# A change to a kernel

A Trainium2 kernel in raw Bass. Each change is traced through the code before it is run; then its result is given, and at the end why.

## The inputs

From the reference program:

~~~python
D_MODEL = 2048
BATCH = 1
SEQ = 256
DEPTH = 1
HEAD_DIM = 64
D_MIX = D_MODEL
N_MIX_HEADS = D_MIX // HEAD_DIM
N_CONV_GROUPS = N_MIX_HEADS // 4
N_FOX_HEADS = (N_MIX_HEADS - N_CONV_GROUPS) // 2
N_NSA_HEADS = N_MIX_HEADS - N_CONV_GROUPS - N_FOX_HEADS
NSA_GROUP = 4
N_NSA_KV = N_NSA_HEADS // NSA_GROUP
D_FOX = N_FOX_HEADS * HEAD_DIM
D_NSA = N_NSA_HEADS * HEAD_DIM
D_NSA_KV = N_NSA_KV * HEAD_DIM
D_CONV = N_CONV_GROUPS * HEAD_DIM
IN_SPLITS = (D_FOX, D_FOX, D_FOX, N_FOX_HEADS,
             D_NSA, D_NSA_KV, D_NSA_KV, D_NSA_KV, D_NSA_KV, D_NSA_KV, D_NSA_KV, 3 * N_NSA_HEADS,
             D_CONV, D_CONV)
D_IN = sum(IN_SPLITS)
D_FF = 4 * D_MODEL
Q_BLOCK = 128
CMP_LEN = 32
CMP_STRIDE = 16
SEL_LEN = 64
N_SEL = 16
WINDOW = 512
CONV_WIDTH = 31
N_BUCKETS = 32
MAX_DISTANCE = 128
EPS = 1e-6
NEG = -1e30
BIG = 1e9
kernel_name = "hybrid_fox_nsa_conformer_adaln_trunk"
_drawn_inputs = setup_inputs
def setup_inputs(seed: int = 0) -> dict:
    key = jax.random.key(seed)
    ks = jax.random.split(key, 24)
    n = jax.random.normal
    f32 = jnp.float32
    L, Dh = CMP_LEN, HEAD_DIM
    return {
        "x": n(ks[0], (BATCH, SEQ, D_MODEL), f32),
        "c": n(ks[1], (BATCH, D_MODEL), f32),
        "w_mod": n(ks[2], (DEPTH, D_MODEL, 6 * D_MODEL), f32) * (0.5 * D_MODEL ** -0.5),
        "b_mod": n(ks[3], (DEPTH, 6 * D_MODEL), f32) * 0.02,
        "norm1_g": 1.0 + 0.05 * n(ks[4], (DEPTH, D_MODEL), f32),
        "w_in": n(ks[5], (DEPTH, D_MODEL, D_IN), f32) * D_MODEL ** -0.5,
        "b_f": jax.random.uniform(ks[6], (DEPTH, N_FOX_HEADS), f32, 3.0, 6.0),
        "w_cmp_k": n(ks[7], (DEPTH, L, Dh, Dh), f32) * (L * Dh) ** -0.5,
        "w_cmp_v": n(ks[8], (DEPTH, L, Dh, Dh), f32) * (L * Dh) ** -0.5,
        "pos_cmp": n(ks[9], (DEPTH, L, Dh), f32) * 0.5,
        "conv_w": n(ks[10], (DEPTH, CONV_WIDTH, D_CONV), f32) * CONV_WIDTH ** -0.5,
        "conv_b": n(ks[11], (DEPTH, D_CONV), f32) * 0.02,
        "conv_ln_g": 1.0 + 0.05 * n(ks[12], (DEPTH, D_CONV), f32),
        "conv_ln_b": n(ks[13], (DEPTH, D_CONV), f32) * 0.02,
        "w_out": n(ks[14], (DEPTH, D_MIX, D_MODEL), f32) * D_MIX ** -0.5,
        "norm2_g": 1.0 + 0.05 * n(ks[15], (DEPTH, D_MODEL), f32),
        "w_mlp1": n(ks[16], (DEPTH, D_MODEL, D_FF), f32) * D_MODEL ** -0.5,
        "w_mlp2": n(ks[17], (DEPTH, D_FF, D_MODEL), f32) * D_FF ** -0.5,
        "rel_bias": n(ks[18], (N_BUCKETS, N_NSA_HEADS), f32) * 0.5,
        "final_g": 1.0 + 0.05 * n(ks[19], (D_MODEL,), f32),
    }
def setup_inputs(seed=0):
    import zlib
    import numpy as np
    out = dict(_drawn_inputs(seed))
    spreads = {}
    factors = {'norm1_g': 6.885,
     'b_f': 4.004,
     'conv_b': 29.718,
     'conv_ln_g': 24.863,
     'conv_ln_b': 62.929,
     'rel_bias': 2.702,
     'norm2_g': 4.973,
     'pos_cmp': 3.029}
    for name, (base, spread) in spreads.items():
        noise = np.random.default_rng([zlib.crc32(name.encode()), seed]).standard_normal(out[name].shape)
        drawn = base * np.exp(spread * noise) if base else spread * noise
        out[name] = __import__('jax').numpy.asarray(drawn.astype(out[name].dtype))
    for name, factor in factors.items():
        out[name] = (out[name] * factor).astype(out[name].dtype)
    return out
~~~

## The kernel

This version passes the check below. Parts that the changes do not touch are left out, as marked.

~~~python
import math
from contextlib import ExitStack
import numpy as np
import concourse.bass as bass
from concourse import mybir
P = 128
D = 2048
S = 256
TT = S // P
KT = D // P
FF = 4 * D
HD = 64
NFOX = 12
NNSA = 12
NKV = 3
NCMP = 15
NCMP0 = 7
CMP_STRIDE = 16
CMP_LEN = 32
CONV_W = 31
CT = 4
D_CONV = CT * P
GW = 512
TAIL = 176
NB = 32
NEG = -1e30
EPS = 1e-6
QUARTERS = 4
HALVES = 8
N_IN = 11
G_OUT = N_IN
G_MLP = G_OUT + 4
N_GROUPS = G_MLP + 8 * QUARTERS
VCOLS = 2 * GW + TAIL
COL_F = 1152
COL_G = COL_F + NFOX
BPAD = 384
CONV_STEPS = CONV_W
assert CONV_W == 4 * (22 - 14) - 1
SUMS = 4 + 8
UNITS = 2 * N_IN
UNIT_HALVES = 4
HALF_K = KT // 2
SECTIONS = ["sh1", "sc1", "sh2", "g1", "sc2", "g2"]
SECTION_ACC = [0, 1, 0, 1, 0, 0]
MOD_FIRST = KT
MOD_AT = list(range(KT)) + list(range(20, 28))
MOD_IN = len(MOD_AT)
MOD_HEADS = [a for a in range(36) if a not in (9, 10, 11, 12, 13, 16)]
MOD_OUT = [4, 3, 3, 0]
assert MOD_FIRST + MOD_IN + len(MOD_HEADS) + sum(MOD_OUT) == 5 * KT
def view(ap, dims, shift=0):
    return bass.AP(ap.tensor, ap.offset + shift, [list(ap.ap[0])] + [list(d) for d in dims])
def build(nc, x_d, c_d, wmod_d, bmod_d, n1_d, n2_d, fg_d, main_d, tail_d, bf_d, wck_d, wcv_d, pos_d,
          convw_d, convb_d, lng_d, lnb_d, rel_d, onehot_d, out_d):
    f32, f32r = mybir.dt.float32, mybir.dt.float32r
    ALU, ACT, AX = mybir.AluOpType, mybir.ActivationFunctionType, mybir.AxisListType
    bias_scratch = nc.dram_tensor("bias_scratch", (NNSA, BPAD), f32, kind="Internal").ap()
    ctx = ExitStack()
    with ctx:
        def sb(name, shape, dt=f32, where=ctx):
            return where.enter_context(nc.sbuf_tensor(name, shape, dt))
        def sem(name):
            return ctx.enter_context(nc.semaphore(name))
        raw = [sb(f"raw{i}", [P, 4 * GW]) for i in range(4)]
        w_hi = [sb(f"w_hi{i}", [P, 2 * GW], f32r) for i in range(4)]
        w_lo = [sb(f"w_lo{i}", [P, 2 * GW], f32r) for i in range(4)]
        mod_raw = [sb(f"mod_raw{i}", [P, D]) for i in range(2)]
        acc = [sb(f"acc{i}", [P, D]) for i in range(2)]
        ident = sb("ident", [P, P])
        ones = sb("ones", [P, P])
        ones_conv = sb("ones_conv", [P, P])
        tri = sb("tri", [P, P])
        causal = sb("causal", [P, S])
        neg_id = sb("neg_id", [P, NFOX])
        neg_id_r = sb("neg_id_r", [P, NFOX], f32r)
        seen = sb("seen", [P, 1])
        c_col = sb("c_col", [P, KT])
        c_tmp = sb("c_tmp", [P, KT])
        c_act = sb("c_act", [P, KT])
        n1 = sb("n1", [P, KT])
        n2 = sb("n2", [P, KT])
        scale_h = sb("scale_h", [P, KT])
        shift_h = sb("shift_h", [P, KT])
        shift2 = sb("shift2", [P, KT])
        ssq = sb("ssq", [P, 3, TT, 4])
        mean_sq = sb("mean_sq", [P, TT])
        root = sb("root", [P, TT])
        rstd = sb("rstd", [P, TT])
        newton = sb("newton", [P, TT])
        bf_b = sb("bf_b", [P, NFOX])
        convw = sb("convw", [P, CT, CONV_W])
        convb = sb("convb", [P, CT])
        table = sb("table", [P, 3])
        lng = sb("lng", [P, CT])
        lnb = sb("lnb", [P, CT])
        pos_t = sb("pos_t", [P, CMP_LEN])
        rel_t = sb("rel_t", [NB, NNSA])
# ... lines 99 to 115 left out
        bias_p = sb("bias_p", [NNSA, BPAD], f32, phase)
        gap = sb("gap", [P, 24 * S + TT * VCOLS + CT * (CONV_W - 1 + S) + CT * S - (3 * D + S + BPAD)], f32, phase)
        xn_t = sb("xn_t", [P, KT, S], f32, phase)
        h_f = [sb(f"h_f{i}", [P, 2 * S], f32, phase) for i in range(2)]
# ... lines 120 to 122 left out
        val = sb("val", [P, TT, VCOLS], f32, phase)
        conv_in = sb("conv_in", [P, CT, CONV_W - 1 + S], f32, phase)
        conv_y = sb("conv_y", [P, CT, S], f32, phase)
        k_swap = sb("k_swap", [P, 3, S], f32, phase)
        score = [sb(f"score{i}", [P, 3 * P], f32, phase) for i in range(3)]
# ... lines 128 to 155 left out
        y_out = [raw[i] for i in range(4)]
        conv_p = [mix[:, i, 0:CT * S].rearrange("p (k t) -> p k t", k=CT) for i in range(TT)]
        p_cmp_t = z_t[:, 18:21, :]
        p_cmp = z_t[:, 0:3, :].rearrange("p k t -> p (k t)").rearrange("p (t h n) -> p t h n", t=TT, h=NNSA)
        s_cmp = z_t[:, 3:5, :].rearrange("p k t -> p (k t)")[:, 0:TT * NNSA * 16]\
            .rearrange("p (t h n) -> p t h n", t=TT, h=NNSA)
        var_b, root_b, inv_b, newton_b = (conv_in[:, i, 0:S] for i in range(4))
        pair = [ctx.enter_context(nc.psum_tensor(f"pair{i}", [P, 2 * GW], f32)) for i in range(2)]
        aux = [ctx.enter_context(nc.psum_tensor(f"aux{i}", [P, GW], f32)) for i in range(4)]
# ... lines 165 to 204 left out
        gate_row = sem("gate_row")
        conv_tap = sem("conv_tap")
        conv_sem = sem("conv_sem")
        ln_ps = sem("ln_ps")
        ln_root = sem("ln_root")
# ... lines 210 to 245 left out
        N_SMALL = 12
        def block_half(tensor, j, width):
            return tensor[(j // 2) % 4][:, (j % 2) * 2 * width:(j % 2 + 1) * 2 * width]
        def result_of(g, bank):
            by_feature = bank[:, :].rearrange("p (k t) -> p k t", k=4)
            if g == 0:
                return conv_in[:, :, CONV_W - 1:], by_feature
            if g == 1:
                return conv_y[:, :, :], by_feature
            if g < 8:
                return z_t[:, 4 * (g - 2):4 * (g - 1), :], by_feature
            at, width = {8: (2 * GW, TAIL), 9: (0, GW), 10: (GW, GW)}[g]
            return val[:, :, at:at + width], bank[:, :].rearrange("p (t n) -> p t n", t=TT)[:, :, 0:width]
        def final_part(i):
            return i // 2, slice(i % 2 * (D // 2), (i % 2 + 1) * (D // 2))
        QUERIES = (2, 3, 4)
        H_AT = [(9, 2), (9, 3), (10, 0), (10, 1)]
        block = ctx.enter_context(nc.Block())
        @block.sync
        def _(sp):
            def weights(g, q, source=None, tail=False):
                if isinstance(g, int) and g == 0:
                    sp.wait_ge(mod_step, MOD_FIRST - 4 + q + 2)
                else:
                    sp.wait_ge(lo_done, (g - 1) * 8 + 2 * q + 2)
                if source is None:
                    source = main_d[g * 4 + q, :, :]
                sp.dma_start(raw[q][:, 0:4 * (TAIL if tail else GW)], source).then_inc(raw_full[q], 16)
            def modulation(m, slot):
                if not (isinstance(m, int) and m < MOD_FIRST + 2):
                    sp.wait_ge(mod_step, m)
                sp.dma_start(mod_raw[slot][:, :], wmod_d[m, :, :]).then_inc(mod_full[slot], 16)
            for m in range(4):
                sp.dma_start(raw[m][:, :], wmod_d[m, :, :]).then_inc(raw_full[m], 16)
            def first_modulation(i):
                for r in range(4):
                    sp.wait_ge(mod_step, i * 4 + (r - 2))
                    sp.dma_start(raw[r][:, :], wmod_d[i * 4 + r, :, :]).then_inc(raw_full[r], 16)
            for tt in range(TT):
                sp.dma_start(x_a[:, tt, :], x_d[tt * P:(tt + 1) * P, :]).then_inc(x_in, 16)
            with sp.Fori(1, MOD_FIRST // 4) as i:
                first_modulation(i)
            m = MOD_FIRST
            for n in range(4 * N_IN):
                half, g = divmod(n // 2, N_IN)
                q = 2 * half + n % 2
                weights(n // 4, n % 4, tail_d[q, :, :] if g == 8 else main_d[g * 4 + q, :, :], g == 8)
                if n in MOD_AT:
                    modulation(m, m % 2)
                    m += 1
            for n in range(len(MOD_HEADS) + MOD_OUT[0]):
                modulation(m, m % 2)
                m += 1
                if n in (8, 12, 16, 20):
                    weights(G_OUT, n // 4 - 2)
            sp.wait_ge(mix_ready, 8)
            for tt in range(TT):
                sp.dma_start(x2[:, tt, :], x_d[tt * P:(tt + 1) * P, :]).then_inc(x2_in, 16)
            for i in range(1, 4):
                for q in range(4):
                    weights(G_OUT + i, q)
                    if q < MOD_OUT[i]:
                        modulation(m, m % 2)
                        m += 1
            def mlp_loads(q):
                for i in range(8):
                    for r in range(4):
                        weights(q * 8 + (G_MLP + i), r)
                        if i < 4 and r == 1:
                            modulation(q * 4 + (5 * KT + i), i % 2)
            mlp_loads(0)
            sp.wait_ge(evac_dve, 4)
            sp.dma_start(acc[1][:, :], fg_d.to_broadcast([P, D])).then_inc(fg_in, 16)
            with sp.Fori(1, QUARTERS) as q:
                mlp_loads(q)
            for i in range(4):
                tt, half = i // 2, i % 2
                sp.wait_ge(y_ok_act if i % 2 else y_ok, i // 2 + 1)
                sp.dma_start(out_d[tt * P:(tt + 1) * P, half * D // 2:(half + 1) * D // 2],
                             y_out[i][:, 0:D // 2]).then_inc(y_out_s, 16)
            sp.wait_ge(y_out_s, 4 * 16)
        @block.gpsimd
        def _(pool):
            n = 0
            def step(ins):
                nonlocal n
                ins.then_inc(pool_c, 1)
                n += 1
                pool.wait_ge(pool_c, n)
            step(nc.gpsimd.memset(ident[:, :], 0.0))
# ... lines 336 to 360 left out
        def _(act):
            A = nc.scalar.activation
            loads = [(c_col[:, :], c_d), (n1[:, :], n1_d), (n2[:, :], n2_d),
                     (rel_t[:, :], rel_d), (onehot[:, :], onehot_d),
                     (bf_b[:, :], bf_d.to_broadcast([P, NFOX])), (convw[:, :, :], convw_d),
                     (convb[:, :], convb_d), (lng[:, :], lng_d), (lnb[:, :], lnb_d),
                     (pos_t[0:HD, :], pos_d), (pos_t[HD:P, :], pos_d)]
            for dst, src in loads:
                act.dma_start(dst, src).then_inc(small_in, 16)
            assert len(loads) == N_SMALL
            act.wait_ge(small_in, 16 * N_SMALL)
            A(c_tmp[:, :], c_col[:, :], ACT.Sigmoid).then_inc(c_sig, 1)
            def sqrt_table(n):
                act.wait_ge(c_sig, 1)
                A(table[:, n:n + 1], c_tmp[:, 0:1], ACT.Sqrt)
# ... lines 376 to 385 left out
            for tt in range(TT):
                A(x_a[:, tt, :], x_a[:, tt, :], ACT.Copy, scale=rstd[:, tt:tt + 1]).then_inc(xn_ok, 1)
            act.wait_ge(bias_ps, 1)
            act.wait_ge(consts, 1)
            A(bias_p[:, P - 1:P - 1 + S], aux[3][0:NNSA, 0:S], ACT.Copy).then_inc(bias_row, 1)
            act.wait_ge(bias_row, 1)
            act.dma_start(bias_scratch[:, :], bias_p[:, :]).then_inc(bias_out, 16)
            for b in range(KT // 2):
                act.wait_ge(xt_ps, b + 1)
                A(xn_t[:, 2 * b:2 * b + 2, :], aux[b % 2][:, :].rearrange("p (k t) -> p k t", k=2),
                  ACT.Copy).then_inc(xt_ok, 1)
            def weight_hi(g, j, width=GW, first=False):
                act.wait_ge(raw_full[j // 2], (g + (1 + MOD_FIRST // 4)) * 16)
                if not (first and j < 4):
                    act.wait_ge(pe_half, g * 8 + j - 3)
                A(w_hi[j % 4][:, 0:2 * width], block_half(raw, j, width), ACT.Copy).then_inc(hi_done, 1)
            def scale_shift(b):
                if b >= 2:
                    act.wait_ge(h_ready, b - 1)
                for k in (2 * b, 2 * b + 1):
                    A(h_f[b % 2][:, (k % 2) * S:(k % 2 + 1) * S], xn_t[:, k, :], ACT.Identity,
                      bias=shift_h[:, k:k + 1], scale=scale_h[:, k:k + 1]).then_inc(h_ok, 1)
            for j in range(2):
                weight_hi(0, j, first=True)
            act.wait_ge(col_ok, 2)
            for b in range(HALF_K // 2):
                scale_shift(b)
                if b < 2:
                    weight_hi(0, 2 + b, first=True)
            def evacuate(g):
                act.wait_ge(pe_half, UNIT_HALVES * (g + 1))
                dst, src = result_of(g, pair[g % 2])
                A(dst, src, ACT.Copy, scale=HD ** -0.5 if g in QUERIES else 1.0).then_inc(evac_act, 1)
            act.wait_ge(bias_out, 16)
            for u in range(UNITS):
                for j in range(UNIT_HALVES):
                    if j == 2 and 1 <= u <= N_IN:
                        evacuate(u - 1)
                    if u == 13 and j == 3:
                        act.wait_ge(evac_add, 2)
                        A(conv_y[:, :, :], conv_y[:, :, :], ACT.Sigmoid).then_inc(conv_sig, 1)
                    tap = UNIT_HALVES * (u - 14) + j - 1
                    if tap >= 0:
                        act.wait_ge(conv_sem, max(1, tap - 1))
                        for ct in range(CT):
                            dst = conv_y[:, ct, :] if tap == 0 else conv_p[tap % 2][:, ct, :]
                            last = A(dst, conv_in[:, ct, tap:tap + S], ACT.Copy if tap else ACT.Identity,
                                     scale=convw[:, ct, tap:tap + 1], bias=0.0 if tap else convb[:, ct:ct + 1])
                        last.then_inc(conv_tap, 1)
                    if (u, j) in H_AT:
                        if (u, j) == H_AT[0]:
                            act.wait_ge(col_ok, 4)
                        scale_shift(HALF_K // 2 + H_AT.index((u, j)))
                    if u:
                        weight_hi(u // 2, u % 2 * UNIT_HALVES + j, TAIL if u % N_IN == 8 else GW)
                    if u == 21 and j == 0:
                        act.wait_ge(evac_add, 9)
                        A(gate[:, :, :], val[:, :, COL_G:COL_G + 3 * NNSA], ACT.Sigmoid)\
                            .then_inc(gate_ok, 1)
                        act.wait_ge(lf_in, 1)
                        A(lf[1][:, :, :], lf[1][:, :, :], ACT.Exp, scale=-1.0).then_inc(lf_exp, 1)
            act.wait_ge(pe_half, 8 * N_IN)
            act.wait_ge(bias_out, 16)
            diag = bass.AP(bias_scratch.tensor, bias_scratch.offset, [[1, P], [BPAD, NNSA], [1, S]])
            act.dma_start(bias_t[:, :, :], diag).then_inc(bias_in, 16)
            for h in range(2):
                act.dma_start(wck[h * HD:(h + 1) * HD, :, :], wck_d[h, :, :, :]).then_inc(cmp_w_in, 16)
                act.dma_start(wcv[h * HD:(h + 1) * HD, :, :], wcv_d[h, :, :, :]).then_inc(cmp_w_in, 16)
            def conv_norm(part):
                if part == 0:
                    act.wait_ge(ln_var, 1)
                    A(root_b, var_b, ACT.Sqrt).then_inc(ln_root, 1)
                else:
                    act.wait_ge(ln_y, 1)
                    A(conv_in[:, :, 0:S], conv_y[:, :, :], ACT.Sigmoid).then_inc(ln_sig, 1)
            def attend(a):
                if a < 36:
                    sign = 1.0 if a < NFOX else -1.0
                    act.wait_ge(s_biased, a + 1)
                    A(score[a % 3][:, 0:P], score[a % 3][:, 0:P], ACT.Exp, scale=sign,
                      bias=neg_max[:, 2 * a:2 * a + 1], accum_out=row_sum[:, 2 * a:2 * a + 1])
                    A(score[a % 3][:, P:3 * P], score[a % 3][:, P:3 * P], ACT.Exp, scale=sign,
                      bias=neg_max[:, 2 * a + 1:2 * a + 2], accum_out=row_sum[:, 2 * a + 1:2 * a + 2])\
                        .then_inc(p_ready, 1)
                b = a - 2
                if 0 <= b < 36:
                    act.wait_ge(t_ready, b + 1)
                    if b >= 2:
# ... lines 474 to 491 left out
            for b in range(8):
                if b < 6:
                    act.wait_ge(mt_ps, b + 1)
                    A(act_hi[:, 2 * b:2 * b + 2, :], aux[b % 2][:, :].rearrange("p (k t) -> p k t", k=2),
                      ACT.Copy).then_inc(mt_hi, 1)
                else:
                    if b == 6:
                        act.wait_ge(mt_ps, 6)
                    A(act_hi[:, 2 * b:2 * b + 2, :], conv_y[:, 2 * (b - 6):2 * (b - 6) + 2, :],
                      ACT.Copy).then_inc(mt_hi, 1)
            def squares(n, cg, sums, junk):
                act.wait_ge(x2_sum, sums)
                for tt in range(TT):
                    A(junk[tt][:, cg * GW:(cg + 1) * GW], x2[:, tt, cg * GW:(cg + 1) * GW], ACT.Square,
                      accum_out=ssq[:, n, tt, cg:cg + 1]).then_inc(act_sq, 1)
# ... lines 507 to 531 left out
            def mlp_quarter(q, first=False, final=False):
                for i in range(8):
                    g = q * 8 + (G_MLP + i)
                    for j in range(HALVES):
                        if j == 4 and 1 <= i <= 4:
                            act.wait_ge(pe_half, g * 8)
                            if not (first and i == 1):
                                act.wait_ge(u_ready, q * 4 + (i - 1))
                            A(relu[:, :], pair[i % 2][:, :], ACT.Relu).then_inc(evac_act, 1)
                        if j == 7 and final and i >= 5:
                            squares(2, i - 5, SUMS - 4 + (i - 4), mod_raw)
                        if j == 4 and final and i == 4:
                            act.wait_ge(pe_mod, 8)
                            for cg in range(4):
                                A(acc[0][:, cg * GW:(cg + 1) * GW], aux[cg][:, :], ACT.Copy)\
                                    .then_inc(gate_row, 1)
                        if not (first and i == 0 and j < 4):
                            weight_hi(g, j)
            mlp_quarter(0, first=True)
# ... lines 551 to 563 left out
        def _(pe):
            mm = nc.tensor.matmul
            def transposed_group(g, par, ready, reach, halves=HALVES, k0=0):
                for j in range(halves):
                    if ready is not None:
                        pe.wait_ge(ready, reach(j))
                    pe.wait_ge(lo_done, g * halves + (j + 1))
# ... lines 571 to 583 left out
            def straight_group(g, par, a_hi, a_lo, ready, reach, width=GW, halves=HALVES, k0=0):
                for j in range(halves):
                    if ready is not None:
                        pe.wait_ge(ready, reach(j))
                    pe.wait_ge(lo_done, g * halves + (j + 1))
# ... lines 589 to 600 left out
            def columns(a, bank, at, tiles=range(KT)):
                for k in tiles:
                    last = mm(bank[:, at + k:at + k + 1], acc[a][:, k * P:(k + 1) * P], ones[:, 0:1],
                              start=True, stop=True)
                last.then_inc(pe_mod, 1)
            def rows(a, banks):
                for cg in range(4):
                    last = mm(banks[cg], ones[:, :], acc[a][:, cg * GW:(cg + 1) * GW], start=True, stop=True)
                last.then_inc(pe_mod, 1)
# ... lines 610 to 627 left out
            def unit(u, par, half, group=straight_group, width=GW, ready=False):
                h_at = (h_ready, lambda j: half * UNIT_HALVES + j + 1) if ready else (None, None)
                extra = dict(halves=UNIT_HALVES, k0=half * HALF_K)
                if group is straight_group:
                    extra["width"] = width
                group(u, par, *([] if group is transposed_group else [act_hi, act_lo]), *h_at, **extra)
            unit(0, 0, 0, transposed_group, ready=True)
            unit(1, 1, 0, transposed_group)
# ... lines 636 to 639 left out
            for u in range(8, N_IN):
# ... lines 641 to 645 left out
                pe.wait_ge(evac_act, u - 1)
                unit(u, u % 2, 0, width=TAIL if u == 8 else GW)
            for u in (N_IN, N_IN + 1):
                pe.wait_ge(evac_act, u - 1)
# ... lines 650 to 669 left out
            def key_of(a, base):
                if a < NFOX:
                    return z_t[base:base + HD, 12 + a // 2, :]
                n = (a - NFOX) // NNSA * NKV + (a - NFOX) % NNSA // 4
                if n % 2 == a % 2:
                    return z_t[base:base + HD, 21 + n // 2, :]
                return k_swap[base:base + HD, n // 2, :]
# ... lines 677 to 695 left out
            def transposes(a):
                pe.wait_ge(p_ready, a + 1)
                if a == 0:
                    pe.wait_ge(evac_add, N_IN)
                if a >= 2:
                    pe.wait_ge(t_act, a - 1)
                for n in range(3):
                    last = nc.tensor.transpose(t_bank[a % 2][:, n * P:(n + 1) * P],
                                               score[a % 3][:, n * P:(n + 1) * P], ident[:, :])
                last.then_inc(t_ready, 1)
            def outputs(a):
                pe.wait_ge(t_act, a + 1)
                unit, r = a // 4, a % 4
                if r == 0 and unit >= 2:
                    pe.wait_ge(o_used, unit - 1)
                at = a * HD if a < NFOX else NFOX * HD + ((a - NFOX) // NNSA * NKV + (a - NFOX) % NNSA // 4) * HD
                out = [o_bank[unit % 2][:, (tt * 4 + r) * HD:(tt * 4 + r + 1) * HD] for tt in range(TT)]
                pt = prob_t[a % 2]
                mm(out[0], pt[:, 0:P], val[:, 0, at:at + HD], start=True, stop=True)
                mm(out[1], pt[:, P:2 * P], val[:, 0, at:at + HD], start=True, stop=False)
                mm(out[1], pt[:, 2 * P:3 * P], val[:, 1, at:at + HD], start=False, stop=True).then_inc(o_ready, 1)
            for a in range(36 + 3):
                if a == 2:
                    pe.wait_ge(conv_sem, CONV_STEPS)
                    for ct in range(CT):
                        last = mm(aux[3][:, 0:S], ones_conv[:, :], conv_y[:, ct, :], start=ct == 0,
                                  stop=ct == CT - 1)
                    last.then_inc(ln_ps, 1)
                if a == 5:
                    pe.wait_ge(ln_sq, 1)
                    for ct in range(CT):
                        last = mm(aux[3][:, S:2 * S], ones_conv[:, :], conv_in[:, ct, 0:S], start=ct == 0,
                                  stop=ct == CT - 1)
                    last.then_inc(ln_ps, 1)
                if a == 14:
# ... lines 731 to 804 left out
            for b in range(KT // 2):
                pe.wait_ge(xn_ok, TT + (TT if b < 4 else 2 * TT))
                if b >= 2:
                    pe.wait_ge(h_ok, 2 * (KT // 2 + b - 1))
# ... lines 809 to 814 left out
            def mlp_up(q):
                with pe.Fori(0, 2) as i:
                    for par in range(2):
                        pe.wait_ge(evac_dve, q * 4 + (3 + par))
                        pe.wait_ge(evac_act, q * 4 + i * 2 + (N_IN - 1 + par))
                        transposed_group(q * 8 + i * 2 + (G_MLP + par), (1 + par) % 2, h2_ready, lambda j: j + 1)
            def mlp_down(q, i, par):
                pe.wait_ge(evac_act, q * 4 + (N_IN + 3 + par))
                pe.wait_ge(evac_dve, q * 4 + i + 3)
                straight_group(q * 8 + i + (G_MLP + 4), (1 + par) % 2, u_hi, u_lo, u_ready,
                               lambda j: q * 4 + (j // 2 + 1))
# ... lines 826 to 836 left out
        def _(dve):
            v = nc.vector
            TS, TTn, STT = v.tensor_scalar, v.tensor_tensor, v.scalar_tensor_tensor
            chain = [0]
            def link(ins):
                ins.then_inc(dve_c, 1)
                chain[0] += 1
                dve.wait_ge(dve_c, chain[0])
            def weight_lo(g, j, width=GW):
                dve.wait_ge(hi_done, g * 8 + (j + 1))
                TTn(w_lo[j % 4][:, 0:2 * width], block_half(raw, j, width),
                    w_hi[j % 4][:, 0:2 * width].bitcast(f32), ALU.subtract).then_inc(lo_done, 1)
            def early_modulation(m, src, full, arrivals):
                half, section, n = m // KT, m // 8 % 2, m % 8
                dve.wait_ge(full, arrivals)
                if half == 0 and n == 0:
                    dve.wait_ge(acc_init[section], 16)
                out = acc[section][:, half * (D // 2):(half + 1) * (D // 2)]
                dve.wait_ge(mod_step, m + 1)
                STT(out, src[:, 0:D // 2], c_act[:, 2 * n:2 * n + 1], out, ALU.mult, ALU.add).then_inc(mod_mid, 1)
                dve.wait_ge(mod_mid, m + 1)
                STT(out, src[:, D // 2:D], c_act[:, 2 * n + 1:2 * n + 2], out, ALU.mult, ALU.add)\
                    .then_inc(mod_step, 1)
            def modulation(m, k, section, src, full, arrivals, first=False):
                dve.wait_ge(full, arrivals)
                if first:
                    dve.wait_ge(acc_init[section], 16)
                dve.wait_ge(mod_step, m + 1)
                out = acc[SECTION_ACC[section]][:, :]
                STT(out, src[:, :], c_act[:, bass.ds(k, 1)], out, ALU.mult, ALU.add).then_inc(mod_step, 1)
            def later_modulation(m):
                n = m - MOD_FIRST
                modulation(m, m % KT, m // KT, mod_raw[n % 2], mod_full[n % 2], 16 * (n // 2 + 1), m % KT == 0)
            def inverse_rms(n):
                dve.wait_ge(act_sq, 4 * TT * (n + 1))
                link(v.tensor_reduce(newton[:, :], ssq[:, n, :, :], AX.X, ALU.add))
                TS(mean_sq[:, :], newton[:, :], 1.0 / D, EPS, ALU.mult, ALU.add).then_inc(dve_ms, 1)
                dve.wait_ge(act_root, n + 1)
                link(v.reciprocal(rstd[:, :], root[:, :]))
                link(TTn(newton[:, :], rstd[:, :], rstd[:, :], ALU.mult))
                link(TTn(newton[:, :], newton[:, :], mean_sq[:, :], ALU.mult))
                link(TS(newton[:, :], newton[:, :], -0.5, 1.5, ALU.mult, ALU.add))
                TTn(rstd[:, :], rstd[:, :], newton[:, :], ALU.mult).then_inc(rstd_ok, 1)
            dve.wait_ge(c_sig, 1)
            TTn(c_act[:, :], c_tmp[:, :], c_col[:, :], ALU.mult).then_inc(mod_step, 1)
            for m in range(MOD_FIRST):
                if m == 10:
                    inverse_rms(0)
                early_modulation(m, raw[m % 4], raw_full[m % 4], 16 * (m // 4 + 1))
            first_tiles, last_tiles = slice(0, HALF_K), slice(HALF_K, KT)
            def scale_shift(tiles):
                shift, scale = (slice(at + tiles.start, at + tiles.stop) for at in (0, KT))
                v.tensor_copy(shift_h[:, tiles], aux[2][:, shift]).then_inc(col_ok, 1)
                STT(scale_h[:, tiles], aux[2][:, scale], 1.0, n1[:, tiles], ALU.add, ALU.mult).then_inc(col_ok, 1)
            for j in range(2):
                weight_lo(0, j)
            dve.wait_ge(pe_mod, 2)
            scale_shift(first_tiles)
            def split_h(n, source, ready, pairs=range(KT // 2)):
                for b in pairs:
                    dve.wait_ge(h_ok, KT * n + 2 * b + 2)
                    src = source[b % 2][:, :].rearrange("p (k t) -> p k t", k=2)
                    v.tensor_copy(act_hi[:, 2 * b:2 * b + 2, :], src).then_inc(h_hi, 1)
                    dve.wait_ge(h_hi, KT // 2 * n + b + 1)
                    TTn(act_lo[:, 2 * b:2 * b + 2, :], src, act_hi[:, 2 * b:2 * b + 2, :].bitcast(f32),
                        ALU.subtract).then_inc(ready, 1)
            def add_tap(tap):
                if tap < 0:
                    dve.wait_ge(conv_sig, 1)
                    TTn(conv_in[:, :, CONV_W - 1:], conv_in[:, :, CONV_W - 1:], conv_y[:, :, :], ALU.mult)\
                        .then_inc(conv_sem, 1)
                elif tap > 0:
                    dve.wait_ge(conv_tap, tap + 1)
                    dve.wait_ge(conv_sem, tap)
                    TTn(conv_y[:, :, :], conv_y[:, :, :], conv_p[tap % 2], ALU.add).then_inc(conv_sem, 1)
            def add_result(u):
                dve.wait_ge(pe_half, UNIT_HALVES * (u + 1))
                dve.wait_ge(evac_act, u - N_IN + 1)
                dst, src = result_of(u - N_IN, pair[u % 2])
                if u - N_IN in QUERIES:
                    STT(dst, src, HD ** -0.5, dst, ALU.mult, ALU.add).then_inc(evac_add, 1)
                else:
                    TTn(dst, dst, src, ALU.add).then_inc(evac_add, 1)
            for b in range(HALF_K // 2):
                split_h(0, h_f, h_ready, [b])
                if b < 2:
                    weight_lo(0, 2 + b)
            dve.wait_ge(bias_out, 16)
            link(v.memset(conv_in[:, :, 0:CONV_W - 1], 0.0))
            m = MOD_FIRST
            for u in range(UNITS):
                for j in range(UNIT_HALVES):
                    if j == 2 and u > N_IN:
                        add_result(u - 1)
                    if (u, j) == (14, 0):
                        add_tap(-1)
                    if u:
                        weight_lo(u // 2, u % 2 * UNIT_HALVES + j, TAIL if u % N_IN == 8 else GW)
                    if UNIT_HALVES * (u - 14) + j - 1 > 0:
                        add_tap(UNIT_HALVES * (u - 14) + j - 1)
                    if j % 2 and 2 * u + j // 2 in MOD_AT:
                        i = m - MOD_FIRST
                        if m < 2 * KT:
                            early_modulation(m, mod_raw[i % 2], mod_full[i % 2], 16 * (i // 2 + 1))
                        else:
                            later_modulation(m)
                        m += 1
                    if (u, j) == (9, 1):
                        dve.wait_ge(pe_mod, 4)
                        scale_shift(last_tiles)
                    if (u, j) in H_AT:
                        b = HALF_K // 2 + H_AT.index((u, j))
                        split_h(0, h_f, h_ready, [b])
                    if u == 20 and j == 3:
                        dve.wait_ge(evac_add, 9)
                        link(TTn(lf[0][:, :, :], val[:, :, COL_F:COL_F + NFOX],
                                 view(bf_b[:, :], [[0, TT], [1, NFOX]]), ALU.add))
                        STT(lf[1][:, :, :], lf[0][:, :, :], -1.0, lf[0][:, :, :], ALU.mult, ALU.max)\
                            .then_inc(lf_in, 1)
                    if u == 21 and j == 2:
                        e, r, r2, s = (lf[i][:, :, :] for i in (1, 2, 3, 4))
                        dve.wait_ge(lf_exp, 1)
                        link(TS(r, e, 2.0, None, ALU.add))
                        link(v.reciprocal(r, r))
                        link(TTn(r, r, e, ALU.mult))
                        link(TTn(r2, r, r, ALU.mult))
                        link(TS(s, r2, 1.0 / 15, None, ALU.mult))
                        for odd in (13, 11, 9, 7, 5, 3):
                            link(STT(s, s, 1.0 / odd, r2, ALU.add, ALU.mult))
                        link(STT(s, s, 1.0, r, ALU.add, ALU.mult))
                        link(TS(lf[0][:, :, :], lf[0][:, :, :], 0.0, None, ALU.min))
                        STT(log_f[:, :, :], s, -2.0, lf[0][:, :, :], ALU.mult, ALU.add).then_inc(lf_ok, 1)
                    if u == 21 and j == 3:
                        dve.wait_ge(gate_ok, 1)
# ... lines 971 to 981 left out
            def bias_of(h, tt):
                n = (tt + 1) * P
                return view(bias_t[:, h, :], [[-1, n]], n - 1)
            def cmp_bias(tt, count):
                at = S - 1 - (CMP_LEN - 1) if tt else P - 1 - (CMP_LEN - 1)
                return view(bias_t[:, :, :], [[S, NNSA], [-CMP_STRIDE, count]], at)
            def compress_inputs(n):
                dve.wait_ge(evac_add, 8)
                dst, tokens, blocks = ((0, 0, 16), (1, 16, 15))[n]
                for odd in range(2):
                    src = z_t[odd * HD:(odd + 1) * HD, 18:21, :]
                    pos = view(pos_t[odd * HD:(odd + 1) * HD, :], [[0, 3], [0, blocks], [1, 16]], 16 * dst)
                    out = view(cmp_in[dst * HD:(dst + 1) * HD, odd:odd + 1, :],
                               [[2 * S, 3], [16, blocks], [1, 16]])
                    last = TTn(out, view(src, [[S, 3], [16, blocks], [1, 16]], tokens), pos, ALU.add)
                last.then_inc(cmp_x, 1)
            def outputs(unit):
# ... lines 999 to 1001 left out
                if a >= NFOX:
# ... lines 1003 to 1007 left out
                    at = NFOX * HD + h * HD
                else:
                    at = a * HD
                r = view(row_r[:, :], [[1, TT], [2, 4], [0, HD]], 2 * a)
                out = view(mix[:, :, :], [[(NFOX + NNSA) * HD, TT], [HD, 4], [1, HD]], at)
                bank = view(o_bank[unit % 2], [[4 * HD, TT], [HD, 4], [1, HD]])
                if a < 24:
                    TTn(out, bank, r, ALU.mult).then_inc(o_used, 1)
                else:
                    t = view(add_t[:, :], [[4 * HD, TT], [HD, 4], [1, HD]])
                    TTn(t, bank, r, ALU.mult).then_inc(o_used, 1)
                    dve.wait_ge(o_used, unit + 1)
                    link(TTn(out, out, t, ALU.add))
            for a in range(36 + 5):
                if a < 36:
# ... lines 1023 to 1026 left out
                    if a < NFOX:
                        for tt, (at, n) in enumerate(((0, P), (P, S))):
                            biased = STT(sc[:, at:at + n], ps[:, at:at + n], f_q[:, tt, a:a + 1],
                                         causal[:, S - n:S], ALU.add, ALU.add)
                        link(biased)
                        for tt, (at, n) in enumerate(((0, P), (P, S))):
                            last = v.tensor_reduce(neg_max[:, 2 * a + tt:2 * a + tt + 1], sc[:, at:at + n],
                                                   AX.X, ALU.max, negate=True)
                    else:
                        if a == NFOX:
                            dve.wait_ge(bias_in, 16)
                        h = (a - NFOX) % NNSA
                        for tt, (at, n) in enumerate(((0, P), (P, S))):
                            last = v.tensor_tensor_reduce(
                                out=sc[:, at:at + n], in0=ps[:, at:at + n], in1=bias_of(h, tt), scale=-1.0,
                                scalar=3e38, op0=ALU.add, op1=ALU.min,
                                accum_out=neg_max[:, 2 * a + tt:2 * a + tt + 1])
                    last.then_inc(s_biased, 1)
# ... lines 1045 to 1047 left out
                if a >= 5 and (a - 5) % 4 == 3:
                    outputs((a - 5) // 4)
                if a in MOD_HEADS:
                    later_modulation(m)
                    m += 1
# ... lines 1053 to 1055 left out
                if a == 2:
                    dve.wait_ge(ln_ps, 1)
                    link(TTn(conv_y[:, :, :], conv_y[:, :, :], view(aux[3][:, 0:S], [[0, CT], [1, S]]),
                             ALU.subtract))
                    TTn(conv_in[:, :, 0:S], conv_y[:, :, :], conv_y[:, :, :], ALU.mult).then_inc(ln_sq, 1)
                if a in (12, 13):
                    dve.wait_ge(pe_half, 8 * N_IN)
                    compress_inputs(a - 12)
                if a == 6:
                    dve.wait_ge(ln_ps, 2)
                    TS(var_b, aux[3][:, S:2 * S], EPS, None, ALU.add).then_inc(ln_var, 1)
                if a == 9:
                    dve.wait_ge(ln_root, 1)
                    link(v.reciprocal(inv_b, root_b))
                    link(TTn(newton_b, inv_b, inv_b, ALU.mult))
                    link(TTn(newton_b, newton_b, var_b, ALU.mult))
                    link(TS(newton_b, newton_b, -0.5, 1.5, ALU.mult, ALU.add))
                    link(TTn(inv_b, inv_b, newton_b, ALU.mult))
                if a == 10:
                    link(TTn(conv_y[:, :, :], conv_y[:, :, :], view(conv_in[:, 2, 0:S], [[0, CT], [1, S]]),
                             ALU.mult))
                if a == 11:
                    for ct in range(CT):
                        last = TS(conv_y[:, ct, :], conv_y[:, ct, :], lng[:, ct:ct + 1], lnb[:, ct:ct + 1],
                                  ALU.mult, ALU.add)
                    last.then_inc(ln_y, 1)
                if a == 16:
                    dve.wait_ge(ln_sig, 1)
                    link(TTn(conv_y[:, :, :], conv_y[:, :, :], conv_in[:, :, 0:S], ALU.mult))
                if a == 15:
                    v.memset(v_cmp[:, :, :], 0.0)
# ... lines 1087 to 1105 left out
                if a == 23:
                    dve.wait_ge(cmp_ps, 3)
                    for tt, count in enumerate((NCMP0, NCMP)):
                        last = TTn(s_cmp[:, tt, :, 0:count],
                                   view(aux[3][:, :], [[16, NNSA], [1, count]], tt * NNSA * 16),
                                   cmp_bias(tt, count), ALU.add)
                    last.then_inc(cmp_sb, 1)
                    dve.wait_ge(cmp_sb, 4)
                    flat = s_cmp[:, :, :, :].rearrange("p t h n -> p (t h) n")
                    link(v.tensor_reduce(cmp_m[:, :], flat, AX.X, ALU.max))
                    TTn(flat, flat, view(cmp_m[:, :], [[1, TT * NNSA], [0, 16]]), ALU.subtract).then_inc(cmp_x, 1)
                if a == 27:
                    dve.wait_ge(cmp_exp, 1)
                    probs = view(p_cmp[:, :, :, :], [[32, TT * NNSA], [1, 16]])
                    link(v.tensor_reduce(cmp_m[:, :], probs, AX.X, ALU.add))
                    link(v.reciprocal(cmp_r[:, :], cmp_m[:, :]))
                    r3 = cmp_r[:, :].rearrange("p (t h) -> p t h", t=TT)
# ... lines 1123 to 1148 left out
            def gated(bank3, row, cols, done):
                gate3 = view(row[:, cols], [[0, TT], [1, GW]])
                if done:
                    dve.wait_ge(x2_sum, done)
                TTn(upd3, bank3, gate3, ALU.mult).then_inc(evac_dve, 1)
            upd3 = upd[:, :].rearrange("p (t n) -> p t n", t=TT)
            bank3 = [pair[i][:, :].rearrange("p (t n) -> p t n", t=TT) for i in range(2)]
            def out_residual(i):
                dve.wait_ge(pe_half, 8 * (G_OUT + i + 1))
                if i == 0:
                    dve.wait_ge(x2_in, 16 * TT)
                    dve.wait_ge(gate_row, 4)
                cols = slice(i * GW, (i + 1) * GW)
                gated(bank3[(1 + i) % 2], acc[1], cols, i)
                dve.wait_ge(evac_dve, i + 1)
                TTn(x2[:, :, cols], x2[:, :, cols], upd3, ALU.add).then_inc(x2_sum, 1)
            m = MOD_FIRST + MOD_IN + len(MOD_HEADS)
            for i in range(4):
# ... lines 1167 to 1178 left out
            dve.wait_ge(pe_mod, 7)
            STT(scale_h[:, :], aux[2][:, KT:2 * KT], 1.0, n2[:, :], ALU.add, ALU.mult).then_inc(col_ok, 1)
            inverse_rms(1)
            dve.wait_ge(rstd_ok, 2)
# ... lines 1183 to 1186 left out
            def square(q, i):
                tiles = slice(4 * i, 4 * i + 4)
                r3 = relu[:, :].rearrange("p (k t) -> p k t", k=4)
                dve.wait_ge(evac_act, q * 4 + (N_IN + i + 1))
                TTn(relu[:, :], relu[:, :], relu[:, :], ALU.mult).then_inc(u_step, 1)
                dve.wait_ge(u_step, q * 8 + (2 * i + 1))
                v.tensor_copy(u_hi[:, tiles, :], r3).then_inc(u_step, 1)
                dve.wait_ge(u_step, q * 8 + (2 * i + 2))
                TTn(u_lo[:, tiles, :], r3, u_hi[:, tiles, :].bitcast(f32), ALU.subtract).then_inc(u_ready, 1)
            def down_sum(q, cg, first=False):
                cols = slice(cg * GW, (cg + 1) * GW)
                dve.wait_ge(pe_half, q * 64 + 8 * (G_MLP + 4 + cg + 1))
                if first:
                    v.tensor_copy(y[:, :, cols], bank3[(1 + cg) % 2]).then_inc(evac_dve, 1)
                else:
                    dve.wait_ge(evac_dve, q * 4 + (cg + 1))
                    TTn(y[:, :, cols], y[:, :, cols], bank3[(1 + cg) % 2], ALU.add).then_inc(evac_dve, 1)
            def gate_y():
                dve.wait_ge(gate_row, 8)
                dve.wait_ge(evac_dve, 4 + 4 * (QUARTERS - 1))
                for cg in range(4):
                    cols = slice(cg * GW, (cg + 1) * GW)
                    link(TTn(y[:, :, cols], y[:, :, cols], view(acc[0][:, cols], [[0, TT], [1, GW]]), ALU.mult))
                    TTn(x2[:, :, cols], x2[:, :, cols], y[:, :, cols], ALU.add).then_inc(x2_sum, 1)
                    yield
            def down_last(cg):
                cols = slice(cg * GW, (cg + 1) * GW)
                done = 4 * QUARTERS + cg + 1
                dve.wait_ge(pe_half, 8 * (N_GROUPS - 4 + cg + 1))
                gated(bank3[(1 + cg) % 2], acc[0], cols, 8 + cg)
                dve.wait_ge(evac_dve, done)
                TTn(x2[:, :, cols], x2[:, :, cols], upd3, ALU.add).then_inc(x2_sum, 1)
                dve.wait_ge(x2_sum, 8 + cg + 1)
                TTn(y[:, :, cols], x2[:, :, cols], view(acc[1][:, cols], [[0, TT], [1, GW]]), ALU.mult)\
                    .then_inc(y_gain, 1)
# ... lines 1222 to 1254 left out
def t5_one_hot():
    n = np.arange(S)
    exact = NB // 2
    nf = np.maximum(n, 1).astype(np.float32)
    large = exact + (np.log(nf / np.float32(exact)) / np.float32(math.log(128 / exact))
                     * np.float32(NB - exact)).astype(np.int32)
    bucket = np.where(n < exact, n, np.minimum(large, NB - 1))
    return np.ascontiguousarray((np.arange(NB)[:, None] == bucket[None, :]).astype(np.float32))
def blocks(w):
    n = w.shape[1] // GW
    return w.reshape(4, 4, P, n, GW).transpose(3, 0, 2, 1, 4).reshape(n * 4, P, 4 * GW)
def by_partition(a, tiles):
    return np.ascontiguousarray(np.asarray(a).reshape(tiles, P).T)
def kernel(x, c, w_mod, b_mod, norm1_g, w_in, b_f, w_cmp_k, w_cmp_v, pos_cmp, conv_w, conv_b, conv_ln_g,
# ... lines 1269 to 1312 left out
    for name, a in host.items():
        a = np.ascontiguousarray(a)
        arrays[f"in_{name}"] = a
        args.append(nc.dram_tensor(f"in_{name}", a.shape, mybir.dt.from_np(a.dtype), kind="ExternalInput").ap())
    out = nc.dram_tensor("out", (S, D), mybir.dt.float32, kind="ExternalOutput").ap()
# ... lines 1318 to 1324 left out
~~~

## The check

Each version is built for the chip and then run in the instruction-level simulator with its race detector on. The run must end, and the outputs must be finite and agree with the reference within bounds. A version can fail by a data race, a semaphore race, a deadlock, NaN or inf, wrong values, a read of memory that it has not written, or a refusal by the build. The simulator fills memory that was never written with NaN and refuses most reads of bytes that still belong to an earlier tile.

## Change 1, to the kernel above

~~~diff
--- before.py
+++ after.py
@@ -36,6 +36,8 @@
 COL_G = COL_F + NFOX
 BPAD = 384
 CONV_STEPS = CONV_W
+VECTOR_TAPS = [tap for tap in range(1, CONV_W) if tap % 3 == 2]
+SCALAR_TAPS = [tap for tap in range(CONV_W) if tap not in VECTOR_TAPS]
 assert CONV_W == 4 * (22 - 14) - 1
 SUMS = 4 + 8
 UNITS = 2 * N_IN
@@ -46,8 +48,8 @@
 MOD_FIRST = KT
 MOD_AT = list(range(KT)) + list(range(20, 28))
 MOD_IN = len(MOD_AT)
-MOD_HEADS = [a for a in range(36) if a not in (9, 10, 11, 12, 13, 16)]
-MOD_OUT = [4, 3, 3, 0]
+MOD_HEADS = [a for a in range(36) if a not in (9, 10, 11, 12, 13, 16, 24, 28)]
+MOD_OUT = [4, 4, 4, 0]
 assert MOD_FIRST + MOD_IN + len(MOD_HEADS) + sum(MOD_OUT) == 5 * KT
 def view(ap, dims, shift=0):
     return bass.AP(ap.tensor, ap.offset + shift, [list(ap.ap[0])] + [list(d) for d in dims])
@@ -286,11 +288,14 @@
             with sp.Fori(1, MOD_FIRST // 4) as i:
                 first_modulation(i)
             m = MOD_FIRST
+            for n in range(2):
+                modulation(m, m % 2)
+                m += 1
             for n in range(4 * N_IN):
                 half, g = divmod(n // 2, N_IN)
                 q = 2 * half + n % 2
                 weights(n // 4, n % 4, tail_d[q, :, :] if g == 8 else main_d[g * 4 + q, :, :], g == 8)
-                if n in MOD_AT:
+                if n in MOD_AT and m < MOD_FIRST + MOD_IN:
                     modulation(m, m % 2)
                     m += 1
             for n in range(len(MOD_HEADS) + MOD_OUT[0]):
@@ -425,10 +430,11 @@
                         act.wait_ge(evac_add, 2)
                         A(conv_y[:, :, :], conv_y[:, :, :], ACT.Sigmoid).then_inc(conv_sig, 1)
                     tap = UNIT_HALVES * (u - 14) + j - 1
-                    if tap >= 0:
-                        act.wait_ge(conv_sem, max(1, tap - 1))
+                    if tap in SCALAR_TAPS:
+                        n = SCALAR_TAPS.index(tap)
+                        act.wait_ge(conv_sem, SCALAR_TAPS[n - 2] + 1 if n > 2 else 1)
                         for ct in range(CT):
-                            dst = conv_y[:, ct, :] if tap == 0 else conv_p[tap % 2][:, ct, :]
+                            dst = conv_y[:, ct, :] if tap == 0 else conv_p[n % 2][:, ct, :]
                             last = A(dst, conv_in[:, ct, tap:tap + S], ACT.Copy if tap else ACT.Identity,
                                      scale=convw[:, ct, tap:tap + 1], bias=0.0 if tap else convb[:, ct:ct + 1])
                         last.then_inc(conv_tap, 1)
@@ -905,10 +911,17 @@
                     dve.wait_ge(conv_sig, 1)
                     TTn(conv_in[:, :, CONV_W - 1:], conv_in[:, :, CONV_W - 1:], conv_y[:, :, :], ALU.mult)\
                         .then_inc(conv_sem, 1)
+                elif tap in VECTOR_TAPS:
+                    dve.wait_ge(conv_sem, tap)
+                    for ct in range(CT):
+                        last = STT(conv_y[:, ct, :], conv_in[:, ct, tap:tap + S], convw[:, ct, tap:tap + 1],
+                                   conv_y[:, ct, :], ALU.mult, ALU.add)
+                    last.then_inc(conv_sem, 1)
                 elif tap > 0:
-                    dve.wait_ge(conv_tap, tap + 1)
+                    n = SCALAR_TAPS.index(tap)
+                    dve.wait_ge(conv_tap, n + 1)
                     dve.wait_ge(conv_sem, tap)
-                    TTn(conv_y[:, :, :], conv_y[:, :, :], conv_p[tap % 2], ALU.add).then_inc(conv_sem, 1)
+                    TTn(conv_y[:, :, :], conv_y[:, :, :], conv_p[n % 2], ALU.add).then_inc(conv_sem, 1)
             def add_result(u):
                 dve.wait_ge(pe_half, UNIT_HALVES * (u + 1))
                 dve.wait_ge(evac_act, u - N_IN + 1)
~~~

### Trace

1. The hunks, in order.
 - Constants: `VECTOR_TAPS` is 2, 5, ..., 29 (10 taps). `SCALAR_TAPS` is 0, 1, 3, 4, 6, ..., 30 (21 taps).
 - `MOD_HEADS` loses 24 and 28. `MOD_OUT` becomes `[4, 4, 4, 0]`.
 - Sync queue: `modulation(16)` and `modulation(17)` move in front of the weight loop. In the loop the load at each `n in MOD_AT` is bounded by `m < MOD_FIRST + MOD_IN`. This touches `mod_raw`, `mod_full`, waits on `mod_step`, and the position relative to `raw` and `raw_full`.
 - Scalar queue: only scalar taps are computed, into `conv_p[n % 2]`, with a new `conv_sem` wait.
 - Vector queue: vector taps are an STT on `conv_y`. Scalar taps wait `conv_tap` at n + 1.

2. Counts. `MOD_HEADS` has 36 - 8 = 28 entries and `MOD_OUT` sums to 12. 16 + 24 + 28 + 12 = 80 = 5 * 16, so the assertion holds. In the sync loop m begins at 18: n = 0..15 load m = 18..33, n = 20..25 load 34..39, and n = 26, 27 are skipped. m leaves at 40, as the vector loop's does after 24 steps. The totals agree.

3. Are the early loads of `mod_raw[0]` and `mod_raw[1]` safe? They carry no wait of their own, since `m < MOD_FIRST + 2`. The queue has just passed `first_modulation(3)`, whose last wait is `mod_step >= 12 + (3 - 2)` = 13. The first scalar squares are in left-out lines and might use `mod_raw` as junk. Even so, the vector engine passes `inverse_rms(0)` at m == 10, with `dve.wait_ge(act_sq, 4 * TT * (n + 1))`, before `mod_step` reaches 13. That closes the early write against such squares.

4. What does `mod_step` count? `c_act` gives 1, and each `early_modulation(m)` adds one, ending at m + 2. After m = 0..15 the value is 17. Value 18 comes only from m = 16. The printed vector code from that loop to the unit loop has no gap, and m = 16 is executed at `if j % 2 and 2 * u + j // 2 in MOD_AT`, first true at u = 0, j = 1.

5. Sync queue by hand after the change.
 - `modulation(16)` and `modulation(17)`: issued without a wait.
 - n = 0: `weights(0, 0)` waits `mod_step >= 14`, then loads raw[0]. `raw_full[0]` reaches 80.
 - n = 0 is in `MOD_AT` and m = 18, so `modulation(18, 0)` runs `sp.wait_ge(mod_step, m)` with m = 18. The queue stands here until modulation 16 is done.
 - n = 1: `weights(0, 1)`, the load of raw[1] that brings `raw_full[1]` from 64 to 80, comes behind that wait.
 Before the change n = 0 and n = 1 issued 16 and 17, both wait-free. The first `mod_step >= 18` came at n = 2, after raw[1] and raw[2] were issued.

6. Does the vector engine need raw[1] before it reaches modulation 16? Its order after `early_modulation(15)` is: `weight_lo(0, 0)`, `weight_lo(0, 1)`, the wait on `pe_mod` 2, `scale_shift(first_tiles)`, then for b = 0..3 `split_h(0, h_f, h_ready, [b])` and, for b < 2, `weight_lo(0, 2 + b)`.
 `weight_lo(0, 2)` has `dve.wait_ge(hi_done, g * 8 + (j + 1))` = 3. `block_half(raw, 2, GW)` is raw[(2 // 2) % 4] = raw[1]. So the third `hi_done` is needed before the unit loop starts.

7. Can the scalar engine supply `hi_done` 3 without that load? Its queue runs `weight_hi(0, 0)` and `weight_hi(0, 1)` from raw[0], which give 2. After `scale_shift(0)` comes `weight_hi(0, 2, first=True)`. Its wait is `raw_full[j // 2] >= (g + (1 + MOD_FIRST // 4)) * 16`, that is `raw_full[1] >= 5 * 16` = 80. Increments to `raw_full[1]` so far are one from the first four loads and three from the loop over i = 1..3: 64. The fifth is `weights(0, 1)`. `first=True` with j < 4 skips only the `pe_half` wait, not this one.

8. The cycle is closed. Sync waits for `mod_step` 18. That is the vector engine's modulation 16, behind `weight_lo(0, 2)`. That waits for `hi_done` 3, from scalar `weight_hi(0, 2)`, which waits for `raw_full[1]` 80. The load for it is behind sync's wait. The Trainium skill says each engine has its own instruction stream and that engines synchronize only through semaphores. It also says a DMA's semaphore wait happens on the issuing sequencer before dispatch, so the later `dma_start` cannot overtake the wait. No timing avoids the cycle. Tensor work adds nothing: no printed line lets it raise `mod_step` or `raw_full`.

9. Could an unseen line raise `mod_step`? The vector engine's own `dve.wait_ge(mod_step, m + 1)` and the slot guard `wait_ge(mod_step, m)` are exact only with one increment per modulation plus one for `c_act`. An extra increment would break both, so none is assumed.

10. The convolution, briefly. Buffer `conv_p[n % 2]` is reused from scalar index n - 2, whose add leaves `conv_sem` at tap + 1, and the wait is `SCALAR_TAPS[n - 2] + 1`. For n = 3 (tap 4) that is tap 1 + 1 = 2. For n = 20 (tap 30) it is tap 27 + 1 = 28. For n = 2 the buffer 0 has no earlier user, since tap 0 writes `conv_y`.
 Vector tap 2 waits `conv_sem` 2, reached after tap 1's add, which itself waited `conv_tap` 2 and hence covers tap 0's write. The last tap, 30, leaves `conv_sem` at 31 = `CONV_STEPS`. The STT operands are SBUF tensors with a [P, 1] scalar, all starting at partition 0. No fault is found there.

11. The shifted head modulations: the sync loop issues `MOD_HEADS` plus four in sequence, and the vector loop takes them one per listed head. The consumers around them are partly left out and are not judged. They lie far behind the stop.

12. Weighed: the one certain fault is the cycle of steps 5 to 8, met at the first input unit on every schedule. The early `mod_raw` writes and the tap split give no earlier failure. The forecast is that the run stops with sync, scalar and vector engines waiting on each other.

Verdict before the run: it deadlocks (chance of passing: 3 in 100).

### Result

The version deadlocked.

~~~text
DeadlockException: Deadlock detected!
simulate(): machine quiescent with 23 timeline(s) still parked — deadlock:
  core 0 I-106: parked on SemWait { wait: SyncWait { sync_type: semaphore, id: 117, ant_name: Some("mod_step"), wait_mode: sem_ge_imm, wait_value: Some(18), wait_reg: None }, receive_overhead_ns: 0 }
  core 0 I-2665: parked on SemWait { wait: SyncWait { sync_type: semaphore, id: 136, ant_name: Some("h_ready"), wait_mode: sem_ge_imm, wait_value: Some(2), wait_reg: None }, receive_overhead_ns: 12 }
  core 0 I-6846: parked on SemWait { wait: SyncWait { sync_type: semaphore, id: 109, ant_name: Some("hi_done"), wait_mode: sem_ge_imm, wait_value: Some(3), wait_reg: None }, receive_overhead_ns: 7 }
  core 0 I-874: parked on SemWait { wait: SyncWait { sync_type: semaphore, id: 125, ant_name: Some("pe_mod"), wait_mode: sem_ge_imm, wait_value: Some(3), wait_reg: None }, receive_overhead_ns: 35 }
[cut]
~~~

## Trying a fix

Steps 5 to 8 found it: the message's `mod_step` 18 is sync before `modulation(18, 0)`, and `hi_done` 3 is vector before `weight_lo(0, 2)`. The message is cut. The repair must issue `weights(0, 1)` before that wait, so in-loop modulation loads should start at n = 2.

~~~diff
--- before.py
+++ after.py
@@ -296,5 +296,5 @@
                 q = 2 * half + n % 2
                 weights(n // 4, n % 4, tail_d[q, :, :] if g == 8 else main_d[g * 4 + q, :, :], g == 8)
-                if n in MOD_AT and m < MOD_FIRST + MOD_IN:
+                if n in MOD_AT and n >= 2:
                     modulation(m, m % 2)
                     m += 1
~~~

Loads 16 and 17 stay early. At n = 2 the queue asks for `mod_step` 18 only after raw[1] and raw[2] are issued, as in the passing version. n = 2..15 load 18..31 and n = 20..27 load 32..39, so m still leaves at 40. The risk is the shifted `MOD_HEADS` and `MOD_OUT`, whose consumers are partly left out; their totals agree. The tap waits recount correctly, so a pass is likely. Chance of passing: 84 in 100.

The patched version passed the check.

The run confirms that the cycle is gone and that this check finds no second fault; the patched version was not run on a chip. The patch cures the fault. Its start at n = 2 is stricter than the cause needs: with n = 1 and the bound on m kept, `weights(0, 1)` would already stand before `modulation(18, 0)`. Given up is the loop's lead, since 18..39 return to their former trips; 16 and 17 stay early. The head lists and tap split passed only together.

## Why change 1 failed

The rule is that a wait on an in-order issuing queue must not need work that depends on a load queued behind it. It comes from the code's waits and from the Trainium skill's DMA page, by which a DMA's semaphore wait happens on the issuing sequencer before dispatch. Before the change the two wait-free requests filled n = 0 and n = 1. A chip would hang by the same cycle; this was not run.

The trace in hindsight. The forecast was right, and steps 5 to 8 decided it.

The counts of step 2 and the convolution waits of step 10 hold when recounted. Step 9 argued about unseen lines; the park on `mod_step` shows that no extra increment arrived. Step 11 left the head modulations open. The patched version keeps those lists and the tap split, so its pass settles them for this check only. The trace named no second fault, and the run showed none.

To carry over. When loads on an in-order issuing queue are moved, recompute the semaphore value that each following load waits for, and check that the work supplying it needs no load queued behind that wait.
